# A change to a kernel

A Trainium2 kernel in raw Bass. Each change is traced through the code before it is run; then its result is given, and at the end why.

## The inputs

From the reference program:

~~~python
D_MODEL = 1024
BATCH = 1
SEQ = 256
DEPTH = 2
CHUNK = 64
Q_BLOCK = 128
ROPE_THETA = 500000.0
EPS = 1e-6
A_HEADS = 4
A_HEAD_DIM = 128
A_ROT = A_HEAD_DIM // 4
IDX_HEADS = 8
IDX_DIM = 64
IDX_ROT = IDX_DIM // 4
TOPK_MAX = 256
B_HEADS = 4
B_NOPE = 128
B_ROPE = 64
B_V = 128
B_Q_RANK = 256
B_KV_RANK = 128
C_HEADS = 4
C_HEAD_DIM = 128
C_LEFT_CHUNKS = 8
C_BAND = (C_LEFT_CHUNKS + 1) * CHUNK
REL_CLIP = 128
N_BRANCH = 3
A_QW = A_HEADS * A_HEAD_DIM
B_OUT = B_HEADS * B_V
C_W = C_HEADS * C_HEAD_DIM
IN_SIZES = (A_QW, A_HEAD_DIM, A_HEAD_DIM, IDX_HEADS * IDX_DIM, IDX_DIM, IDX_HEADS,
            B_Q_RANK, B_KV_RANK, B_ROPE, C_W, C_W, C_W, N_BRANCH * D_MODEL)
N_IN = (A_QW + 2 * A_HEAD_DIM + IDX_HEADS * IDX_DIM + IDX_DIM + IDX_HEADS
        + B_Q_RANK + B_KV_RANK + B_ROPE + 3 * C_W + N_BRANCH * D_MODEL)
N_GROUPS = 4
EXPERTS_PER_GROUP = 8
N_EXPERTS = N_GROUPS * EXPERTS_PER_GROUP
TOP_K_EXPERT = 2
D_EXPERT = 256
_drawn_inputs = setup_inputs
def setup_inputs(seed: int = 0) -> dict:
    key = jax.random.key(seed)
    ks = jax.random.split(key, 24)
    L = DEPTH
    f32 = jnp.float32
    def nrm(k, shape, fan):
        return jax.random.normal(k, shape, f32) * (fan ** -0.5)
    def gain(k, shape):
        return 1.0 + 0.05 * jax.random.normal(k, shape, f32)
    return {
        "x": jax.random.normal(ks[0], (BATCH, SEQ, D_MODEL), f32),
        "attn_norm_g": gain(ks[1], (L, D_MODEL)),
        "w_in": nrm(ks[2], (L, D_MODEL, N_IN), D_MODEL),
        "b_q_norm_g": gain(ks[3], (L, B_Q_RANK)),
        "b_w_uq": nrm(ks[4], (L, B_Q_RANK, B_HEADS * (B_NOPE + B_ROPE)), B_Q_RANK),
        "b_kv_norm_g": gain(ks[5], (L, B_KV_RANK)),
        "b_w_ukv": nrm(ks[6], (L, B_KV_RANK, B_HEADS * (B_NOPE + B_V)), B_KV_RANK),
        "c_rel_bias": 0.2 * jax.random.normal(ks[7], (L, C_HEADS, 2 * REL_CLIP + 1), f32),
        "w_proj_a": nrm(ks[8], (L, A_QW, D_MODEL), A_QW),
        "w_proj_b": nrm(ks[9], (L, B_OUT, D_MODEL), B_OUT),
        "w_proj_c": nrm(ks[10], (L, C_W, D_MODEL), C_W),
        "w_out": nrm(ks[11], (L, D_MODEL, D_MODEL), D_MODEL),
        "ffn_norm_g": gain(ks[12], (L, D_MODEL)),
        "w_group": nrm(ks[13], (L, D_MODEL, N_GROUPS), D_MODEL),
        "b_group": 0.01 * jax.random.normal(ks[14], (L, N_GROUPS), f32),
        "w_router": nrm(ks[15], (L, D_MODEL, N_EXPERTS), D_MODEL),
        "b_router": 0.01 * jax.random.normal(ks[16], (L, N_EXPERTS), f32),
        "w_gate": nrm(ks[17], (L, N_EXPERTS, D_MODEL, D_EXPERT), D_MODEL),
        "w_up": nrm(ks[18], (L, N_EXPERTS, D_MODEL, D_EXPERT), D_MODEL),
        "w_down": nrm(ks[19], (L, N_EXPERTS, D_EXPERT, D_MODEL), D_EXPERT),
        "final_norm_g": gain(ks[20], (D_MODEL,)),
    }
def setup_inputs(seed=0):
    import zlib
    import numpy as np
    out = dict(_drawn_inputs(seed))
    spreads = {}
    factors = {'b_q_norm_g': 4.706, 'b_group': 2.835}
    for name, (base, spread) in spreads.items():
        noise = np.random.default_rng([zlib.crc32(name.encode()), seed]).standard_normal(out[name].shape)
        drawn = base * np.exp(spread * noise) if base else spread * noise
        out[name] = __import__('jax').numpy.asarray(drawn.astype(out[name].dtype))
    for name, factor in factors.items():
        out[name] = (out[name] * factor).astype(out[name].dtype)
    return out
~~~

## The kernel

This version passes the check below. Parts that the changes do not touch are left out, as marked.

~~~python
from contextlib import ExitStack
import numpy as np
import concourse.bass as bass
from concourse import mybir
F32 = mybir.dt.float32
U32 = mybir.dt.uint32
I32 = mybir.dt.int32
ALU = mybir.AluOpType
ACT = mybir.ActivationFunctionType
AX_X = mybir.AxisListType.X
P = 128
L = 2
D = 1024
T = 256
TT = T // P
KC = D // P
CHUNK = 64
EPS = 1e-6
H = 4
HD = 128
IH, ID = 8, 64
TOPK = 64
BQ, BKV, BR = 256, 128, 64
A_ROT, I_ROT = HD // 4, ID // 4
N_IN = 6408
REL = 128
G, EPG = 4, 8
E = G * EPG
FE = 256
SLOTS = 32
XG = P // SLOTS
NG = E // XG
LATE_FROM = SLOTS
SCORE_GATE = 9
NEG = -1.0e30
REPL = -3.0e38
O_AQ, O_KV, O_IQ, O_IK, O_IW = 0, 512, 768, 1280, 1344
O_BQ, O_BKV, O_BKR = 1352, 1608, 1736
O_CQ, O_CK, O_CV, O_GL = 1800, 2312, 2824, 3336
RING = 6
BLK = 4096
NT = 18
PER_SET = 6
PER_LAYER = NT + PER_SET * NG
TOKEN_BLOCKS = [(0, 512), (512, 1024), (1024, 1352), (1352, 1800)]
B_CQ, B_CK, B_CV, B_GL, B_PROJ, B_WO = 4, 5, 6, 7, 13, 16
PROJ_ORDER = "cba"
SET_ORDER = [("gu", 0), ("gu", 1), ("gu", 2), ("gu", 3), ("d", 0), ("d", 2)]
GU_SLOT = [0, 1, 2, 3]
D_SLOT = [4, 4, 5, 5]
C_ID, C_U, C_ONE, C_M = 0, 128, 256, 384
C_CA, C_SA = 640, 640 + 2 * A_ROT
C_CI, C_SI = C_SA + 2 * A_ROT, C_SA + 2 * A_ROT + 2 * I_ROT
C_CB, C_SB = C_SI + 2 * I_ROT, C_SI + 2 * I_ROT + 2 * BR
C_IOTA = C_SB + 2 * BR
NCONST = C_IOTA + SLOTS
S_GA, S_GF, S_GQ, S_GKV, S_R = 0, KC, 2 * KC, 2 * KC + 2, 2 * KC + 3
NSMALL = S_R + KC * (G + E)
NUP = 2 * H * (HD + BR) + H * 2 * HD
def shape_constants():
    c = np.zeros((P, NCONST), np.float32)
    c[:, C_ID:C_ID + P] = np.eye(P)
    c[:, C_U:C_U + P] = np.triu(np.ones((P, P)), 1)
    c[:, C_ONE:C_ONE + P] = 1.0
    c[:CHUNK, C_M + 3 * CHUNK:C_M + 4 * CHUNK] = NEG
    for rot, oc, os in ((A_ROT, C_CA, C_SA), (I_ROT, C_CI, C_SI), (BR, C_CB, C_SB)):
        pos = np.arange(T, dtype=np.float32)
        inv = np.float32(500000.0) ** (-np.arange(0, rot, 2, dtype=np.float32) / np.float32(rot))
        ang = pos[:, None] * inv[None, :].astype(np.float32)
        cos, sin = np.cos(ang), np.sin(ang)
        for tt in range(TT):
            r = slice(tt * P, tt * P + P)
            c[:, oc + tt * rot:oc + (tt + 1) * rot] = np.concatenate([cos[r], cos[r]], 1)
            c[:, os + tt * rot:os + (tt + 1) * rot] = np.concatenate([-sin[r], sin[r]], 1)
    c[:, C_IOTA:C_IOTA + SLOTS] = np.arange(SLOTS)
    c[:, C_IOTA + LATE_FROM:C_IOTA + SLOTS] = -5.0
    return c
class Signal:
    def __init__(self, ctx, nc, name, per, unit=1):
        self.sem = ctx.enter_context(nc.semaphore(name))
        self.name, self.per, self.unit, self.sent = name, per, unit, 0
    def by(self, ins, times=1):
        ins.then_inc(self.sem, self.unit)
        self.sent += times
    def need(self, eng, l, n=None):
        n = self.per if n is None else n
        value = (l * self.per + n) * self.unit
        eng.wait_ge(self.sem, value)
class Steps:
    def __init__(self, ctx, nc, name):
        self.sem = ctx.enter_context(nc.semaphore(name))
        self.base, self.count = 0, 0
    def by(self, ins):
        ins.then_inc(self.sem, 1)
        self.count += 1
    def wait(self, eng):
        eng.wait_ge(self.sem, self.base + self.count)
    def then(self, eng, *instructions):
        for ins in instructions:
            self.by(ins)
        self.wait(eng)
def build(nc, a):
    FORI = True
    ctx = ExitStack()
    with ctx:
        def sb(name, shape, dt=F32):
            return ctx.enter_context(nc.sbuf_tensor(name, shape, dt))
        def sig(name, per, unit=1):
            return Signal(ctx, nc, name, per, unit)
        ps = ctx.enter_context(nc.psum_tensor("ps", [P, 8, 512], F32))
        ring = sb("ring", [P, RING, BLK])
        x = sb("x", [P, TT, D])
        xn = sb("xn", [P, TT, D])
        hT = sb("hT", [P, KC, T])
        cst = sb("cst", [P, NCONST])
        small = sb("small", [P, L, NSMALL])
        rbias = sb("rbias", [P, L, G + E])
        wup = sb("wup", [P, NUP])
        cbias = sb("cbias", [P, H, T])
        gates = sb("gates", [P, 3 * KC, T])
        aqT = sb("aqT", [P, H, T])
        keysT = sb("keysT", [P, 2, T])
        iqT = sb("iqT", [P, IH // 2, T])
        bcqT = sb("bcqT", [P, 2, T])
        bckvT = sb("bckvT", [P, T])
        qnT = sb("qnT", [P, H, T])
        knT = sb("knT", [P, H, T])
        qrT = sb("qrT", [P, 2, T])
        krT = sb("krT", [P, T])
        vB = sb("vB", [P, TT, H * HD])
        cqT = sb("cqT", [P, H, T])
        ckT = sb("ckT", [P, H, T])
        cv = sb("cv", [P, TT, H * HD])
        zkv = sb("zkv", [P, TT, 2 * HD])
        st = sb("st", [P, 64])
        st8 = sb("st8", [P, 8])
        flag = sb("flag", [P, 1], I32)
        gf = gates[:].rearrange("p c t -> p (c t)")
        zaq = gf[:, 0:1024].rearrange("p (a n) -> p a n", a=TT)
        ziq = gf[:, 1024:2048].rearrange("p (a n) -> p a n", a=TT)
        zb = gf[:, 2048:2816].rearrange("p (a n) -> p a n", a=TT)
        zik = gf[:, 2816:3072].rearrange("p (a s n) -> p a s n", a=TT, s=2)
        zkr = gf[:, 3072:3328].rearrange("p (a s n) -> p a s n", a=TT, s=2)
        ziw = gf[:, 3328:3344].rearrange("p (a n) -> p a n", a=TT)
        score = gf[:, SCORE_GATE * 512:SCORE_GATE * 512 + 512].rearrange("p (a n) -> p a n", a=TT)
        logits = iqT[:].rearrange("p s t -> p s t")
        xnf = xn[:].rearrange("p a d -> p (a d)")
        probsT = xnf[:, 0:1024].rearrange("p (k h q) -> p k h q", k=2, h=H)
        rope1 = xnf[:, 1024:1536]
        rope2 = xnf[:, 1536:2048]
        probs = xnf[:, 1024:2048].rearrange("p (h k) -> p h k", h=H)
        relu = xnf[:, 1024:2048].rearrange("p (b n) -> p b n", b=2)
        zqr = xnf[:, 0:512].rearrange("p (a n) -> p a n", a=TT)
        mixT = xnf.rearrange("p (c t) -> p c t", c=KC)
        sel = gf[:, 0:2048].rearrange("p (a n) -> p a n", a=TT)
        selwT = gf[:, 2048:4096].rearrange("p (g t) -> p g t", g=NG)
        xg = gf[:, 4096:5120].rearrange("p (k s) -> p k s", k=KC)
        yg = gf[:, 5120:6144].rearrange("p d -> p d")
        cf = ckT[:].rearrange("p h t -> p (h t)")
        selw = vB[:].rearrange("p a n -> p (a n)")
        selw1 = knT[:].rearrange("p h t -> p (h t)")
        selws = [selw, selw1]
        sw = cf[:, 0:256]
        hid = cf[:, 256:512]
        th = cf[:, 512:768]
        hidT = cf[:, 768:1024].rearrange("p (f s) -> p f s", f=2)
        cvf = cv[:].rearrange("p a n -> p (a n)")
        lg = cvf[:, 0:72].rearrange("p (a n) -> p a n", a=TT)
        g8 = cvf[:, 72:88].rearrange("p (a n) -> p a n", a=TT)
        m8 = cvf[:, 88:104].rearrange("p (a n) -> p a n", a=TT)
        i8 = cvf[:, 104:120].rearrange("p (a n) -> p a n", a=TT).bitcast(U32)
        prod = cvf[:, 120:184].rearrange("p (a n) -> p a n", a=TT)
        ein = cvf[:, 184:200].rearrange("p (a n) -> p a n", a=TT)
        e8 = cvf[:, 200:216].rearrange("p (a n) -> p a n", a=TT)
        j8 = cvf[:, 216:232].rearrange("p (a n) -> p a n", a=TT).bitcast(U32)
        fi = cvf[:, 232:240].rearrange("p (a n) -> p a n", a=TT)
        ohg = cvf[:, 240:248].rearrange("p (a n) -> p a n", a=TT)
        eg = cvf[:, 248:256].rearrange("p (a n) -> p a n", a=TT)
        rw = cvf[:, 256:272].rearrange("p (n a) -> p n a", a=TT)
        oh1 = cvf[:, 272:288].rearrange("p (a n) -> p a n", a=TT)
        oh2 = cvf[:, 288:304].rearrange("p (a n) -> p a n", a=TT)
        ce = cvf[:, 304:320].rearrange("p (a n) -> p a n", a=TT)
        comb = cvf[:, 320:384].rearrange("p (a n) -> p a n", a=TT)
        asg = cvf[:, 384:448].rearrange("p (a n) -> p a n", a=TT)
        rk = cvf[:, 448:512].rearrange("p (a n) -> p a n", a=TT)
        late = cvf[:, 512:576].rearrange("p (a n) -> p a n", a=TT)
        cnt = cvf[:, 576:577]
        thl = aqT[:].rearrange("p h t -> p (h t)")[:, 0:512].rearrange("p (a n) -> p a n", a=TT)
        hidl = cqT[:].rearrange("p h t -> p (h t)")[:, 0:512].rearrange("p (a n) -> p a n", a=TT)
        hidTl = cqT[:].rearrange("p h t -> p (h t)")[:, 512:1024].rearrange("p (f t) -> p f t", f=2)
        ident = cst[:, C_ID:C_ID + P]
        tri = cst[:, C_U:C_U + P]
        ones = cst[:, C_ONE:C_ONE + P]
        iota = cst[:, C_IOTA:C_IOTA + SLOTS]
        def mask_of(qt):
            return cst[:, C_M + P:C_M + 2 * P] if qt == 0 else cst[:, C_M:C_M + T]
        def keys(qt):
            return (qt + 1) * P
        consts_in = sig("consts_in", 0, 16)
        rbias_in = sig("rbias_in", 0, 16)
        fgain_in = sig("fgain_in", 0, 16)
        up_in = sig("up_in", 1, 16)
        cb_in = sig("cb_in", 1, 16)
# ... lines 204 to 234 left out
        o_sb = sig("o_sb", 6)
        gate_ps = sig("gate_ps", 12)
        gate_sb = sig("gate_sb", 12)
        proj_ps = sig("proj_ps", 12)
        proj_used = sig("proj_used", 12)
        wo_half = sig("wo_half", 1)
        wo_ps = sig("wo_ps", 4)
        cb_masked = sig("cb_masked", 1)
        route_ps = sig("route_ps", 1)
        gdiff_sb = sig("gdiff_sb", 2)
        gexp_sb = sig("gexp_sb", 2)
        asg_sb = sig("asg_sb", 1)
        rank_ps = sig("rank_ps", 1)
        flag_sb = sig("flag_sb", 1)
        sel_sb = sig("sel_sb", 2)
        selw_sb = sig("selw_sb", 2)
        selwT_ps = sig("selwT_ps", 4)
        selwT_sb = sig("selwT_sb", 4)
        gath_ps = sig("gath_ps", 2 * NG)
        xg_sb = sig("xg_sb", 2 * NG)
        gu_ps = sig("gu_ps", NG)
        tanh_sb = sig("tanh_sb", NG)
        silu_sb = sig("silu_sb", NG)
        hid_sb = sig("hid_sb", NG)
        hidT_ps = sig("hidT_ps", NG)
        hidT_sb = sig("hidT_sb", NG)
        down_ps = sig("down_ps", NG)
        yg_sb = sig("yg_sb", 2 * NG)
        sw_sb = sig("sw_sb", NG)
        comb_ps = sig("comb_ps", 2 * NG)
        x_added = sig("x_added", 4 + 4 * NG)
        late_gu_in = [sig(f"late_gu_in{l}", 0, 16) for l in range(L)]
        late_d_in = [sig(f"late_d_in{l}", 0, 16) for l in range(L)]
        late_gu_ps = [sig(f"late_gu_ps{l}", 0) for l in range(L)]
        late_tanh = [sig(f"late_tanh{l}", 0) for l in range(L)]
        late_silu = [sig(f"late_silu{l}", 0) for l in range(L)]
        late_hid = [sig(f"late_hid{l}", 0) for l in range(L)]
        late_hidT_ps = [sig(f"late_hidT_ps{l}", 0) for l in range(L)]
        late_hidT_sb = [sig(f"late_hidT_sb{l}", 0) for l in range(L)]
        late_added = [sig(f"late_added{l}", 0) for l in range(L)]
        late_done = [sig(f"late_done{l}", 0) for l in range(L)]
        out_ready = sig("out_ready", 0)
        out_done = sig("out_done", 0, 16)
        def slot(s):
            return ring[:, s, :]
        def slot_k(s, n, k=KC):
            return ring[:, s, 0:k * n].rearrange("p (k n) -> p k n", k=k)
        def freed(l, i):
            if i < 4:
                return tok_ps, l, 2 * i + 2
            if i in (B_CQ, B_CK):
                return ckq_ps, l, 2 * (i - B_CQ) + 2
            if i == B_CV:
                return cv_ps, l, 2
            if i < B_PROJ:
                return gate_ps, l, 2 * (i - B_GL) + 2
            if i < B_WO:
                return proj_ps, l, 4 * (i - B_PROJ) + 4
            if i == B_WO:
                return wo_half, l, 1
            if i == B_WO + 1:
                return wo_ps, l, 4
            g, s = divmod(i - NT, PER_SET)
            return (gu_ps if SET_ORDER[s][0] == "gu" else down_ps), l, g + 1
        def loop_sets(eng, body):
            body(0, True, False)
            if FORI:
                with eng.Fori(1, NG - 1) as g:
                    body(g, False, False)
            else:
                for g in range(1, NG - 1):
                    body(g, False, False)
            body(NG - 1, False, True)
        times = (NG - 2) if FORI else 1
        def rep(g):
            return times if not isinstance(g, int) else 1
        pool_const = sig("pool_const", 0)
        step = Steps(ctx, nc, "step")
        fgain = gf[:, 0:D]
        UNITS = [("c", 0), ("c", 1), ("b", 0), ("b", 1), ("a", 0), ("a", 1)]
        HEAD_AT = {"a": [0, 1, 2, 3], "b": [0, 2, 1, 3], "c": [0, 1, 2, 3]}
        PT_COUNT = [1, 3, 4, 6, 7, 9]
        SELW_BANKS = [2, 3, 6, 7]
        def copy_tokens(eng, l, tt, signal, copy):
            for i in range(4):
                tok_ps.need(eng, l, 2 * i + tt + 1)
                b = ps[:, (4 + 2 * i + tt) % 8, :]
                if i == 0:
                    moves = [(zaq[:, tt, :], b)]
                elif i == 1:
                    moves = [(zkv[:, tt, :], b[:, 0:256]), (ziq[:, tt, 0:256], b[:, 256:512])]
                elif i == 2:
                    moves = [(ziq[:, tt, 256:512], b[:, 0:256]), (zik[:, tt, 0, :], b[:, 256:320]),
                             (zik[:, tt, 1, :], b[:, 256:320]), (ziw[:, tt, :], b[:, 320:328])]
                else:
                    moves = [(zb[:, tt, :], b[:, 0:384]), (zkr[:, tt, 0, :], b[:, 384:448]),
                             (zkr[:, tt, 1, :], b[:, 384:448])]
                for dst, src in moves:
                    signal.by(copy(dst, src))
        def route(V, l):
            route_ps.need(V, l)
            step.then(V, V.tensor_tensor(lg, ps[:, 4, 0:2 * (G + E)].rearrange("p (a n) -> p a n", a=TT),
                                         rbias[:, l, :].unsqueeze(1).to_broadcast([P, TT, G + E]), ALU.add))
            step.then(V, V.memset(g8[:], REPL))
            step.then(V, V.tensor_copy(g8[:, :, 0:G], lg[:, :, 0:G]))
            step.then(V, *[V.max(m8[:, tt, :], g8[:, tt, :]) for tt in range(TT)])
            step.then(V, *[V.max_index(i8[:, tt, :], m8[:, tt, :], g8[:, tt, :]) for tt in range(TT)])
            step.then(V, V.tensor_copy(fi[:, :, 0:1], i8[:, :, 0:1]),
                      V.tensor_tensor(eg, lg[:, :, 0:G], m8[:, :, 0:1].to_broadcast([P, TT, G]), ALU.subtract))
            gdiff_sb.by(V.tensor_tensor(ohg, iota[:, 0:G].unsqueeze(1).to_broadcast([P, TT, G]),
                                        fi[:, :, 0:1].to_broadcast([P, TT, G]), ALU.is_equal))
            gdiff_sb.need(V, l, 1)
            step.then(V, *[V.tensor_tensor(prod[:, tt, :].rearrange("p (g e) -> p g e", g=G),
                                           lg[:, tt, G:G + E].rearrange("p (g e) -> p g e", g=G),
                                           ohg[:, tt, :].unsqueeze(2).to_broadcast([P, G, EPG]), ALU.mult)
                           for tt in range(TT)])
            step.then(V, *[V.tensor_reduce(ein[:, tt, :], prod[:, tt, :].rearrange("p (g e) -> p e g", g=G),
                                           AX_X, ALU.add) for tt in range(TT)])
            step.then(V, *[V.max(e8[:, tt, :], ein[:, tt, :]) for tt in range(TT)])
            step.then(V, *[V.max_index(j8[:, tt, :], e8[:, tt, :], ein[:, tt, :]) for tt in range(TT)])
            step.then(V, V.tensor_copy(fi[:, :, 1:3], j8[:, :, 0:2]))
            gdiff_sb.by(V.tensor_tensor(rw[:, 0, :], e8[:, :, 1], e8[:, :, 0], ALU.subtract))
            step.then(V, V.tensor_tensor(oh1, iota[:, 0:EPG].unsqueeze(1).to_broadcast([P, TT, EPG]),
                                         fi[:, :, 1:2].to_broadcast([P, TT, EPG]), ALU.is_equal),
                      V.tensor_tensor(oh2, iota[:, 0:EPG].unsqueeze(1).to_broadcast([P, TT, EPG]),
                                      fi[:, :, 2:3].to_broadcast([P, TT, EPG]), ALU.is_equal))
            step.then(V, V.tensor_tensor(ce, oh1, oh2, ALU.add))
            for tt in range(TT):
                last = V.tensor_tensor(asg[:, tt, :].rearrange("p (g e) -> p g e", g=G),
                                       ohg[:, tt, :].unsqueeze(2).to_broadcast([P, G, EPG]),
                                       ce[:, tt, :].unsqueeze(1).to_broadcast([P, G, EPG]), ALU.mult)
                if tt == 0:
                    step.then(V, last)
            asg_sb.by(last)
            gexp_sb.need(V, l, 2)
            step.then(V, V.tensor_reduce(rw[:, 2, :], eg, AX_X, ALU.add),
                      V.tensor_scalar(rw[:, 3, :], rw[:, 1, :], 1.0, None, ALU.add))
            step.then(V, V.tensor_tensor(rw[:, 4, :], rw[:, 2, :], rw[:, 3, :], ALU.mult))
            step.then(V, V.reciprocal(rw[:, 5, :], rw[:, 4, :]))
            step.then(V, V.tensor_scalar(rw[:, 6, :], rw[:, 5, :], 0.5, None, ALU.mult))
            step.then(V, V.tensor_tensor(rw[:, 7, :], rw[:, 6, :], rw[:, 1, :], ALU.mult))
            step.then(V, V.tensor_tensor(oh1, oh1, rw[:, 6, :].unsqueeze(2).to_broadcast([P, TT, EPG]), ALU.mult),
                      V.tensor_tensor(oh2, oh2, rw[:, 7, :].unsqueeze(2).to_broadcast([P, TT, EPG]), ALU.mult))
            step.then(V, V.tensor_tensor(ce, oh1, oh2, ALU.add))
            step.then(V, *[V.tensor_tensor(comb[:, tt, :].rearrange("p (g e) -> p g e", g=G),
                                           ohg[:, tt, :].unsqueeze(2).to_broadcast([P, G, EPG]),
                                           ce[:, tt, :].unsqueeze(1).to_broadcast([P, G, EPG]), ALU.mult)
                           for tt in range(TT)])
            rank_ps.need(V, l)
            asg_sb.need(V, l)
            step.then(V, V.scalar_tensor_tensor(rk, ps[:, 5, 0:2 * E].rearrange("p (a n) -> p a n", a=TT), 1.0,
                                                asg, ALU.add, ALU.mult))
            step.then(V, V.tensor_scalar(rk, rk, -1.0, None, ALU.add))
            for tt in range(TT):
                sel_sb.by(V.tensor_tensor(sel[:, tt, :].rearrange("p (e s) -> p e s", e=E),
                                          iota.unsqueeze(1).to_broadcast([P, E, SLOTS]),
                                          rk[:, tt, :].unsqueeze(2).to_broadcast([P, E, SLOTS]), ALU.is_equal))
            for tt in range(TT):
                sel_sb.need(V, l, tt + 1)
                selw_sb.by(V.tensor_tensor(selws[tt].rearrange("p (e s) -> p e s", e=E),
                                           sel[:, tt, :].rearrange("p (e s) -> p e s", e=E),
                                           comb[:, tt, :].unsqueeze(2).to_broadcast([P, E, SLOTS]), ALU.mult))
            step.then(V, V.tensor_scalar(late, rk, LATE_FROM - 0.5, None, ALU.is_gt),
                      V.tensor_reduce(cnt, ps[:, 5, 2 * E:3 * E], AX_X, ALU.max))
            step.then(V, V.tensor_tensor(late, late, comb, ALU.mult))
            flag_sb.by(V.tensor_scalar(flag[:], cnt, LATE_FROM + 0.5, None, ALU.is_gt))
        def if_late(eng, l, body):
            flag_sb.need(eng, l)
            any_late = eng.value_load(flag[0:1, 0:1], min_val=0, max_val=1)
            with eng.If(any_late > 0):
                body_start, each = body
                body_start()
                with eng.Fori(0, NG) as g:
                    for j in range(XG):
                        each(g, j)
        def late_stream(sp, l):
            def start():
                gu_ps.need(sp, l)
                down_ps.need(sp, l)
            def each(g, j):
                late_done[l].need(sp, 0, XG * g + (j + 1))
                i = g * PER_SET + (l * PER_LAYER + NT)
                src = a["stream"][bass.ds(i + GU_SLOT[j], 1)].rearrange("b p n -> p (b n)")
                sp.dma_start(ring[:, 0, :], src).then_inc(late_gu_in[l].sem, 16)
                src = a["stream"][bass.ds(i + D_SLOT[j], 1)].rearrange("b p n -> p (b n)")
                h = (j % 2) * BLK // 2
                sp.dma_start(ring[:, 1, 0:BLK // 2], src[:, h:h + BLK // 2]).then_inc(late_d_in[l].sem, 16)
            if_late(sp, l, (start, each))
        def late_products(pe, l):
            def start():
                down_ps.need(pe, l)
                pe.sem_inc(late_done[l].sem, 1)
            def each(g, j):
                e1 = XG * g + (j + 1)
                late_gu_in[l].need(pe, 0, e1)
                w = ring[:, 0, :].rearrange("p (k n) -> p k n", k=KC)
                for tt in range(TT):
                    for k in range(KC):
                        ins = pe.matmul(ps[:, tt, :], hT[:, k, tt * P:(tt + 1) * P], w[:, k, :],
                                        start=k == 0, stop=k == KC - 1)
                ins.then_inc(late_gu_ps[l].sem, 1)
                late_hid[l].need(pe, 0, TT * XG * g + TT * (j + 1))
                for f in range(2):
                    for tt in range(TT):
                        ins = pe.transpose(ps[:, 2, f * T + tt * P:f * T + (tt + 1) * P],
                                           hidl[:, tt, f * P:(f + 1) * P], ident)
                ins.then_inc(late_hidT_ps[l].sem, 1)
                late_hidT_sb[l].need(pe, 0, e1)
                late_d_in[l].need(pe, 0, e1)
                w = ring[:, 1, 0:BLK // 2].rearrange("p (f n) -> p f n", f=2)
                for tt in range(TT):
                    for half in range(2):
                        for f in range(2):
                            ins = pe.matmul(ps[:, 4 + 2 * tt + half, :], hidTl[:, f, tt * P:(tt + 1) * P],
                                            w[:, f, half * 512:(half + 1) * 512], start=f == 0, stop=f == 1)
                ins.then_inc(late_done[l].sem, 1)
            if_late(pe, l, (start, each))
        def late_tanhs(act, l):
            def each(g, j):
                e1 = XG * g + (j + 1)
                late_gu_ps[l].need(act, 0, e1)
                for tt in range(TT):
                    act.activation(thl[:, tt, :], ps[:, tt, 0:FE], ACT.Tanh, scale=0.5).then_inc(late_tanh[l].sem, 1)
                late_hidT_ps[l].need(act, 0, e1)
                act.activation(hidTl, ps[:, 2, :].rearrange("p (f t) -> p f t", f=2),
                               ACT.Copy).then_inc(late_hidT_sb[l].sem, 1)
            if_late(act, l, (lambda: None, each))
        def late_sums(V, l):
            def each(g, j):
                for tt in range(TT):
                    n = TT * XG * g + (TT * j + tt + 1)
                    late_tanh[l].need(V, 0, n)
                    V.scalar_tensor_tensor(thl[:, tt, :], thl[:, tt, :], 1.0, ps[:, tt, 0:FE],
                                           ALU.add, ALU.mult).then_inc(late_silu[l].sem, 1)
                    late_silu[l].need(V, 0, n)
                    w = late[:, tt, bass.ds(XG * g + j, 1)]
                    V.scalar_tensor_tensor(hidl[:, tt, :], thl[:, tt, :], w, ps[:, tt, FE:2 * FE],
                                           ALU.mult, ALU.mult).then_inc(late_hid[l].sem, 1)
                late_done[l].need(V, 0, XG * g + (j + 2))
                for n in range(4):
                    xs = x[:, n // 2, (n % 2) * 512:(n % 2 + 1) * 512]
                    ins = V.tensor_tensor(xs, xs, ps[:, 4 + n, :], ALU.add)
                    ins.then_inc(late_added[l].sem, 1)
                late_added[l].need(V, 0, 4 * XG * g + 4 * (j + 1))
            if_late(V, l, (lambda: None, each))
        block = ctx.enter_context(nc.Block())
        @block.sync
        def _(sp):
            sp.dma_start(x[:], a["x"].rearrange("b (t p) d -> p (b t) d", p=P)).then_inc(consts_in.sem, 16)
            sp.dma_start(cst[:], a["consts"]).then_inc(consts_in.sem, 16)
            sp.dma_start(small[:], a["small"].rearrange("l p n -> p l n")).then_inc(consts_in.sem, 16)
            stream = a["stream"]
            for l in range(L):
                for i in range(NT):
                    s = i % RING
                    if l or i >= RING:
                        j = l * PER_LAYER + i - RING
                        f, fl, fn = freed(j // PER_LAYER, j % PER_LAYER)
                        f.need(sp, fl, fn)
                    n = BLK
                    if i < len(TOKEN_BLOCKS):
                        n = KC * (TOKEN_BLOCKS[i][1] - TOKEN_BLOCKS[i][0])
                    slot_in[s].by(sp.dma_start(ring[:, s, 0:n], stream[l * PER_LAYER + i, :, 0:n]))
                def one_set(g, first, last):
                    for s, (kind, j) in enumerate(SET_ORDER):
                        if first:
                            f, fl, fn = freed(l, NT - PER_SET + s)
                            f.need(sp, fl, fn)
                        else:
                            (gu_ps if kind == "gu" else down_ps).need(sp, l, g)
                        i = g * PER_SET + (l * PER_LAYER + NT + s)
                        src = stream[bass.ds(i, 1)].rearrange("b p n -> p (b n)")
                        slot_in[s].by(sp.dma_start(ring[:, s, :], src), rep(g))
                loop_sets(sp, one_set)
                late_stream(sp, l)
            out_ready.need(sp, 0, 2)
            sp.dma_start(a["out"].rearrange("b (t p) d -> p (b t) d", p=P), xn[:]).then_inc(out_done.sem, 16)
            out_done.need(sp, 0, 1)
        @block.gpsimd
        def _(pool):
            pool.memset(st[:, 40:44], -0.5).then_inc(pool_const.sem, 1)
            pool_const.need(pool, 0, 1)
            pool.dma_start(rbias[:], a["rbias"].rearrange("l n -> (l n)").partition_broadcast(P)
                           .rearrange("p (l n) -> p l n", l=L)).then_inc(rbias_in.sem, 16)
            for l in range(L):
                if l:
                    b_ps.need(pool, l - 1)
                    logit_sb.need(pool, l - 1, 2)
                up_in.by(pool.dma_start(wup[:], a["up"][l]))
                cb_in.by(pool.dma_start(cbias[:].rearrange("p h t -> p (h t)"), a["rel"][l]))
                cb_in.need(pool, l)
                if not l:
                    consts_in.need(pool, 0, 3)
                for h in range(H):
                    cb_masked.by(pool.tensor_tensor(cbias[:, h, :], cbias[:, h, :], mask_of(1), ALU.add))
                for n, (lo, hi) in enumerate(((0, 2), (4, 8), (0, 2))):
                    var_ready.need(pool, l, n + 1)
                    rstd_ready.by(pool.tensor_tensor(st[:, lo + 8:hi + 8], st[:, lo:hi],
                                                     st[:, 40:40 + hi - lo], ALU.pow))
            var_ready.need(pool, L, 1)
            rstd_ready.by(pool.tensor_tensor(st[:, 8:10], st[:, 0:2], st[:, 40:42], ALU.pow))
            x_added.need(pool, L - 1)
            fgain_in.by(pool.dma_start(fgain, a["final_gain"].partition_broadcast(P)))
        @block.tensor
        def _(pe):
            def mm(out, lhsT, rhs, start=True, stop=True):
                return pe.matmul(out, lhsT, rhs, start=start, stop=stop)
            def slot_k(s, n, k=KC):
                return ring[:, s, 0:k * n].rearrange("p (k n) -> p k n", k=k)
            def arrived(l, i):
                slot_in[i % RING].need(pe, l, i // RING + 1)
            def turn_norm(l, half):
                for tt in range(TT):
                    xn_ready.need(pe, l, 2 * half + tt + 1)
                for k in range(KC):
                    for tt in range(TT):
                        o = (k % 2) * T + tt * P
                        ins = pe.transpose(ps[:, k // 2, o:o + P], xn[:, tt, k * P:(k + 1) * P], ident)
                    xnT_ps_inc(ins, k)
            def xnT_ps_inc(ins, k):
                if k % 2:
                    xnT_ps.by(ins)
            def tokens_by(bank, n, i, tt):
                w = slot_k(i % RING, n)
                for k in range(KC):
                    ins = mm(ps[:, bank, 0:n], hT[:, k, tt * P:(tt + 1) * P], w[:, k, :], k == 0, k == KC - 1)
                return ins
            def features_by(bank, i, m0):
                w = slot_k(i % RING, 512)
                for m in (m0, m0 + 1):
                    for k in range(KC):
                        ins = mm(ps[:, bank, (m - m0) * T:(m - m0 + 1) * T], w[:, k, m * P:(m + 1) * P],
                                 hT[:, k, :], k == 0, k == KC - 1)
                return ins
            def gather(l, g):
                for q in range(2):
                    n = 2 * g + q
                    if isinstance(g, int) and g == 0:
                        pass
                    else:
                        xg_sb.need(pe, l, n - 1)
                    for k in range(4 * q, 4 * q + 4):
                        for tt in range(TT):
                            ins = mm(ps[:, q, (k % 4) * P:(k % 4 + 1) * P], xn[:, tt, k * P:(k + 1) * P],
                                     sel[:, tt, bass.ds(g * P, P)], tt == 0, tt == TT - 1)
                    gath_ps.by(ins, rep(g))
            def gate_up(l, g, first):
                for j in range(XG):
                    slot_in[GU_SLOT[j]].need(pe, l, NT // RING + 1 + g)
                xg_sb.need(pe, l, 2 * g + 2)
                if not first:
                    hid_sb.need(pe, l, g)
                for k in range(KC):
                    for j in range(XG):
                        w = ring[:, GU_SLOT[j], :].rearrange("p (k n) -> p k n", k=KC)
                        ins = mm(ps[j * SLOTS:(j + 1) * SLOTS, 2, :], xg[:, k, j * SLOTS:(j + 1) * SLOTS],
                                 w[:, k, :], k == 0, k == KC - 1)
                gu_ps.by(ins, rep(g))
            def turn_hidden(l, g):
                hid_sb.need(pe, l, g + 1)
                for f in range(2):
                    ins = pe.transpose(ps[:, 3, f * P:(f + 1) * P], hid[:, f * P:(f + 1) * P], ident)
                hidT_ps.by(ins, rep(g))
            def down(l, g, first):
                hidT_sb.need(pe, l, g + 1)
                for s in sorted(set(D_SLOT)):
                    slot_in[s].need(pe, l, NT // RING + 1 + g)
                if not first:
                    yg_sb.need(pe, l, 2 * g)
                for half in range(2):
                    for f in range(2):
                        for j in range(XG):
                            w = ring[:, D_SLOT[j], :].rearrange("p (e f n) -> p e f n", e=2, f=2)
                            ins = mm(ps[j * SLOTS:(j + 1) * SLOTS, 4 + half, :],
                                     hidT[:, f, j * SLOTS:(j + 1) * SLOTS],
                                     w[:, j % 2, f, half * 512:(half + 1) * 512], f == 0, f == 1)
                down_ps.by(ins, rep(g))
            def combine(l, g, tt, times_):
                if tt == 0:
                    yg_sb.need(pe, l, 2 * g + 2)
                    sw_sb.need(pe, l, g + 1)
                x_added.need(pe, l, 4 * g + (4 + 2 * tt))
                for half in range(2):
                    ins = mm(ps[:, 6 + half, :], sw[:, tt * P:(tt + 1) * P], yg[:, half * 512:(half + 1) * 512])
                comb_ps.by(ins, times_)
            consts_in.need(pe, 0, 3)
            for l in range(L):
                turn_norm(l, 0)
                hT_dve.need(pe, l, 4)
                hT_act.need(pe, l, 4)
                for n in range(8):
                    i, tt = n // 2, n % 2
                    if tt == 0:
                        arrived(l, i)
                    tok_ps.by(tokens_by((4 + n) % 8, TOKEN_BLOCKS[i][1] - TOKEN_BLOCKS[i][0], i, tt))
                zdone = [1, 3, 7, 10]
                for n in range(4):
                    i = B_CQ + n // 2
                    if n % 2 == 0:
                        arrived(l, i)
                    (z_act if n % 2 == 0 else z_dve).need(pe, l, zdone[n // 2])
                    ckq_ps.by(features_by(4 + n, i, 2 * (n % 2)))
                arrived(l, B_CV)
                for tt in range(TT):
                    (z_act if tt == 0 else z_dve).need(pe, l, zdone[2])
                    cv_ps.by(tokens_by(tt, 512, B_CV, tt))
                z_act.need(pe, l, 10)
                z_dve.need(pe, l, 10)
                for n in range(4):
                    src = zaq if n < 2 else ziq
                    roped.need(pe, l, 1 if n < 2 else 3)
                    if n >= 2:
                        c_sb.need(pe, l, n - 1)
                    for h in range(4):
                        ins = pe.transpose(ps[:, 2 + n, h * P:(h + 1) * P], src[:, n % 2, h * P:(h + 1) * P], ident)
# ... lines 650 to 739 left out
                def turn_probs(u):
                    m, qt = UNITS[u]
                    probs_sb.need(pe, l, u + 1)
                    if u:
                        probsT_sb.need(pe, l, PT_COUNT[u - 1])
                    for kt in range(qt + 1):
                        for pos in range(H):
                            ins = pe.transpose(ps[:, 4 + kt, pos * P:(pos + 1) * P],
                                               probs[:, pos, kt * P:(kt + 1) * P], ident)
                        probsT_ps.by(ins)
                def values(u):
                    m, qt = UNITS[u]
                    probsT_sb.need(pe, l, PT_COUNT[u])
                    if u:
                        o_sb.need(pe, l, u)
                    for pos in range(H):
                        h = HEAD_AT[m][pos]
                        for kt in range(qt + 1):
                            v = {"a": zkv[:, kt, HD:2 * HD], "b": vB[:, kt, h * HD:(h + 1) * HD],
                                 "c": cv[:, kt, h * HD:(h + 1) * HD]}[m]
                            ins = mm(ps[:, 6, pos * P:(pos + 1) * P], v, probsT[:, kt, pos, :], kt == 0, kt == qt)
                    o_ps.by(ins)
# ... lines 762 to 834 left out
                def one_set(g, first, last):
                    gate_up(l, g, first)
                    if not first:
                        combine(l, g - 1, 0, rep(g))
                    if not last:
                        gather(l, g + 1)
                    if not first:
                        combine(l, g - 1, 1, rep(g))
                    turn_hidden(l, g)
                    down(l, g, first)
# ... lines 845 to 850 left out
            def copy(out, in_, scale=1.0):
                return act.activation(out, in_, ACT.Copy, scale=scale)
            def banks_hT(l, half):
                for k in range(KC // 2, KC):
                    xnT_ps.need(act, l, 4 * half + k // 2 + 1)
                    gain = small[:, l, (S_GF if half else S_GA) + k:(S_GF if half else S_GA) + k + 1]
                    hT_act.by(copy(hT[:, k, :], ps[:, k // 2, (k % 2) * T:(k % 2 + 1) * T], gain))
# ... lines 858 to 958 left out
        def _(dve):
            V = dve
            def copy(out, in_, scale=None):
                if scale is None:
                    return V.tensor_copy(out, in_)
                return V.tensor_scalar(out, in_, scale, None, ALU.mult)
            def mean_square(l, half):
                step.then(V, *[V.tensor_tensor_reduce(xn[:, tt, :], x[:, tt, :], x[:, tt, :], 1.0, 0.0,
                                                      ALU.mult, ALU.add, st[:, 2 + tt:3 + tt]) for tt in range(TT)])
                var_ready.by(V.tensor_scalar(st[:, 0:2], st[:, 2:4], 1.0 / D, EPS, ALU.mult, ALU.add))
            def norm(l, half):
                mean_square(l, half)
                rstd_ready.need(V, l, 3 if half else 1)
                for tt in range(TT):
                    xn_ready.by(V.tensor_scalar(xn[:, tt, :], x[:, tt, :], st[:, 8 + tt:9 + tt], None, ALU.mult))
                for k in range(KC // 2):
                    xnT_ps.need(V, l, 4 * half + k // 2 + 1)
                    gain = small[:, l, (S_GF if half else S_GA) + k:(S_GF if half else S_GA) + k + 1]
                    hT_dve.by(copy(hT[:, k, :], ps[:, k // 2, (k % 2) * T:(k % 2 + 1) * T], gain))
# ... lines 978 to 995 left out
            def heads(t, n):
                return t.rearrange("p a (n r) -> p a n r", n=n)
            def index_score(l, qt):
# ... lines 999 to 1001 left out
                for b in (range(2) if qt == 0 else range(2, 6)):
                    relu_sb.need(V, l, b + 1)
                    count = 4 if qt == 0 else 2
                    for m in range(count):
# ... lines 1006 to 1009 left out
                        if first:
                            ins = V.tensor_scalar(out, r, w, None, ALU.mult)
                        else:
                            ins = V.scalar_tensor_tensor(out, r, w, out, ALU.mult, ALU.add)
# ... lines 1014 to 1020 left out
            def top_keys(qt):
                out = score[:, qt, 0:keys(qt)]
                for _ in range(TOPK // 8):
                    step.then(V, V.max(st8[:], out))
                    step.then(V, V.match_replace(out, st8[:], out, REPL))
                step.then(V, V.tensor_scalar(out, out, REPL / 2, NEG, ALU.is_gt, ALU.mult))
# ... lines 1027 to 1053 left out
            for l in range(L):
# ... lines 1055 to 1062 left out
                rope(l, 4, zkr, 2, BR, C_CB, C_SB)
                step.then(V, V.tensor_scalar(ziw, ziw, float(IH ** -0.5 * ID ** -0.5), None, ALU.mult))
                junk = rope1[:, 0:BQ]
                roped.need(V, l, 5)
# ... lines 1067 to 1073 left out
                for n, (o, w) in enumerate(((0, BQ), (BQ, BKV))):
                    for tt in range(TT):
                        bn_ready.by(V.tensor_scalar(zb[:, tt, o:o + w], zb[:, tt, o:o + w],
                                                    st[:, 12 + 2 * n + tt:13 + 2 * n + tt], None, ALU.mult))
                turn_ps.need(V, l, 2)
                turn_dve.by(copy(aqT[:, :, P:2 * P], ps[:, 3, :].rearrange("p (h t) -> p h t", h=4)))
# ... lines 1080 to 1120 left out
                def hidden(g, first):
                    tanh_sb.need(V, l, g + 1)
                    silu_sb.by(V.scalar_tensor_tensor(th, th, 1.0, ps[:, 2, 0:FE], ALU.add, ALU.mult), rep(g))
                    if not first:
                        hidT_ps.need(V, l, g)
                    silu_sb.need(V, l, g + 1)
                    hid_sb.by(V.tensor_tensor(hid, th, ps[:, 2, FE:2 * FE], ALU.mult), rep(g))
                def gathered(g, n):
                    for q in range(2):
                        gath_ps.need(V, l, 2 * g + q + 1)
                        gain = small[:, l, S_GF + 4 * q:S_GF + 4 * q + 4].unsqueeze(2).to_broadcast([P, 4, P])
                        xg_sb.by(V.tensor_tensor(xg[:, 4 * q:4 * q + 4, :],
                                                 ps[:, q, :].rearrange("p (k s) -> p k s", k=4), gain, ALU.mult), n)
                def add_back(g, tt, n):
                    comb_ps.need(V, l, 2 * g + tt + 1)
                    for half in range(2):
                        xs = x[:, tt, half * 512:(half + 1) * 512]
                        x_added.need(V, l, 4 * g + (2 * tt + half + 1))
                        x_added.by(V.tensor_tensor(xs, xs, ps[:, 6 + half, :], ALU.add), n)
                gathered(0, 1)
                def one_set(g, first, last):
                    hidden(g, first)
                    if not first:
                        add_back(g - 1, 0, rep(g))
                    if not last:
                        gu_ps.need(V, l, g + 1)
                        gathered(g + 1, rep(g))
                    if not first:
                        add_back(g - 1, 1, rep(g))
# ... lines 1150 to 1160 left out
def blocks(w, k):
    return w.reshape(k, P, -1).transpose(1, 0, 2).reshape(P, -1)
def kernel(**inputs):
# ... lines 1164 to 1168 left out
    up = np.zeros((L, P, NUP), np.float32)
    for l in range(L):
# ... lines 1171 to 1191 left out
        up[l] = np.concatenate([blocks(i["b_w_uq"][l], 2), i["b_w_ukv"][l]], 1)
    at = np.minimum(P + np.arange(P)[:, None] - np.arange(T)[None, :], REL) + REL
    rel = i["c_rel_bias"][:, :, at].transpose(0, 2, 1, 3).reshape(L, P, H * T)
    arrays = {
# ... lines 1196 to 1200 left out
    a = {n: nc.dram_tensor(f"in_{n}", v.shape, mybir.dt.from_np(v.dtype), kind="ExternalInput").ap()
         for n, v in arrays.items()}
    a["out"] = nc.dram_tensor("out_dram", (1, T, D), F32, kind="ExternalOutput").ap()
# ... lines 1204 to 1207 left out
~~~

## The check

Each version is built for the chip and then run in the instruction-level simulator with its race detector on. The run must end, and the outputs must be finite and agree with the reference within bounds. A version can fail by a data race, a semaphore race, a deadlock, NaN or inf, wrong values, a read of memory that it has not written, or a refusal by the build. The simulator fills memory that was never written with NaN and refuses most reads of bytes that still belong to an earlier tile.

## Change 1, to the kernel above

~~~diff
--- before.py
+++ after.py
@@ -30,7 +30,7 @@
 SLOTS = 32
 XG = P // SLOTS
 NG = E // XG
-LATE_FROM = SLOTS
+LATE_FROM = 8
 SCORE_GATE = 9
 NEG = -1.0e30
 REPL = -3.0e38
@@ -402,11 +402,12 @@
             flag_sb.need(eng, l)
             any_late = eng.value_load(flag[0:1, 0:1], min_val=0, max_val=1)
             with eng.If(any_late > 0):
-                body_start, each = body
-                body_start()
+                start, each, end = body
+                start()
                 with eng.Fori(0, NG) as g:
                     for j in range(XG):
                         each(g, j)
+                end()
         def late_stream(sp, l):
             def start():
                 gu_ps.need(sp, l)
@@ -419,7 +420,7 @@
                 src = a["stream"][bass.ds(i + D_SLOT[j], 1)].rearrange("b p n -> p (b n)")
                 h = (j % 2) * BLK // 2
                 sp.dma_start(ring[:, 1, 0:BLK // 2], src[:, h:h + BLK // 2]).then_inc(late_d_in[l].sem, 16)
-            if_late(sp, l, (start, each))
+            if_late(sp, l, (start, each, lambda: late_done[l].need(sp, 0, E + 1)))
         def late_products(pe, l):
             def start():
                 down_ps.need(pe, l)
@@ -448,7 +449,7 @@
                             ins = pe.matmul(ps[:, 4 + 2 * tt + half, :], hidTl[:, f, tt * P:(tt + 1) * P],
                                             w[:, f, half * 512:(half + 1) * 512], start=f == 0, stop=f == 1)
                 ins.then_inc(late_done[l].sem, 1)
-            if_late(pe, l, (start, each))
+            if_late(pe, l, (start, each, lambda: None))
         def late_tanhs(act, l):
             def each(g, j):
                 e1 = XG * g + (j + 1)
@@ -458,7 +459,7 @@
                 late_hidT_ps[l].need(act, 0, e1)
                 act.activation(hidTl, ps[:, 2, :].rearrange("p (f t) -> p f t", f=2),
                                ACT.Copy).then_inc(late_hidT_sb[l].sem, 1)
-            if_late(act, l, (lambda: None, each))
+            if_late(act, l, (lambda: None, each, lambda: None))
         def late_sums(V, l):
             def each(g, j):
                 for tt in range(TT):
@@ -476,7 +477,7 @@
                     ins = V.tensor_tensor(xs, xs, ps[:, 4 + n, :], ALU.add)
                     ins.then_inc(late_added[l].sem, 1)
                 late_added[l].need(V, 0, 4 * XG * g + 4 * (j + 1))
-            if_late(V, l, (lambda: None, each))
+            if_late(V, l, (lambda: None, each, lambda: None))
         block = ctx.enter_context(nc.Block())
         @block.sync
         def _(sp):
~~~

### Trace

1. The hunks in order.
 - `LATE_FROM = 8`, formerly 32. It touches the `C_IOTA` columns of `cst`, the threshold for `late` and the threshold for `flag`. `SLOTS`, and every shape derived from it, stay the same.
 - `if_late` unpacks `start, each, end` and calls `end()` after the `Fori`, inside the `If`.
 - `late_stream` passes `late_done[l].need(sp, 0, E + 1)` as its end.
 - `late_products`, `late_tanhs` and `late_sums` pass an empty end.

2. The constant table. `c[:, C_IOTA + LATE_FROM:C_IOTA + SLOTS] = -5.0` now sets entries 8..31 to -5; entries 0..7 stay 0..7. Do the other readers of `iota` survive? `route` uses `iota[:, 0:G]` (0..3) and `iota[:, 0:EPG]` (0..7), both intact and with nothing to spare. In `sel`, `is_equal` compares with `rk`: ranks 0..7 match once, ranks of 8 and more match nothing, and an unassigned token has `rk` = (rank+1)*0-1 = -1, which is not -5. No false selection arises.

3. Do the two thresholds agree? `late` is `rk > 7.5`, so rank 8 onward. `flag` is `cnt > 8.5`, so a count of 9, whose highest rank is 8. They agree. There are 256 tokens with two experts each over 32 experts, a mean of 16, so some expert must exceed 8. The `If` is therefore certain to be taken in both layers, whereas 32 was rarely or never exceeded. The late path has to be traced as live code.

4. Arithmetic of the late path. `late` is multiplied by `comb`, which holds the factor 0.5 from `rw[:, 6, :]`. `thl` becomes (tanh(g/2)+1)*g and `hidl` is that times the late weight times up. The ordinary path forms (tanh+1)*g*u and weights it by `comb` through `selw`. The 0.5 appears once in each. The late input `hT` is `xn` with gain `S_GF` (`banks_hT` and the DVE half), the same product as `xg`. Tokens that are not late have weight 0. Each assignment is counted once.

5. Stream indices. For g=0, j=0..3, `GU_SLOT[j]` gives blocks 0..3 of the set; `D_SLOT` gives 4,4,5,5, with `h` = 0,2048,0,2048. The ordinary view `(e f n)` with e=2, f=2, n=1024 has 2048 columns per expert, so the half is right. For g=7 the block is l*66+18+42+5 = l*66+65, at most 131, inside 2*66 blocks. `late[:, tt, ds(4g+j)]` reaches 31, which is in bounds.

6. Counts of `late_done`. PE adds 1 in `start`, then one per expert. SP trip (0,0) needs 1; trip (3,2) needs 15, reached after 14 experts; trip (7,3) needs 32. V at (0,0) needs 2, at (7,3) needs 33. The new end needs E+1 = 33 with `per` 0 and unit 1. PE delivers exactly 1+32. No cycle: the last PE increment needs only the DMAs, `late_hid` and `late_hidT_sb`, none of which wait on `end`.

7. What does the new wait order? Layer 1's load of slot 0 uses `freed`, which gives `gu_ps` of layer 0's set 7, already reached before the late loads. Could that DMA overwrite `ring[:, 0, :]` while late matmuls read it? SP first executes `late_done` ≥ 33, and the increment is on the last down matmul. The Trainium skill (TensorE: Matmul & The Clock Gate) states that matmuls complete in program order, so reads of slots 0 and 1 are finished. The wait is inside the `If`, and the late DMAs are too.

8. DMA semaphores. One load per semaphore is in flight: the next needs `late_done`, and PE raised that after waiting 16*e1 on both `late_gu_in` and `late_d_in`. The first pair follows `gu_ps` and `down_ps` complete, so the ordinary readers of slots 0 and 1 are done. No two DMAs can fill one count.

9. Banks 0 and 1. The first late matmul follows `gate_up` of set 7, which waited for `xg_sb` 16, so the gather reads are over. On trip e+1 the same banks are overwritten after PE passed `late_hid` = 2e; each `late_hid` follows `late_silu`, which follows `late_tanh`. Example (0,1): `late_hid` 2 was waited in (0,0). For one `tt`, ACT reads its bank first and V only after `late_tanh` n = TT*XG*g+TT*j+tt+1; ACT may then be on the other bank. No bank collision appears.

10. Bank 2. Prior use is gate/up of set 7, read by ACT and V; `turn_hidden` waited `hid_sb` 8. Each late transpose set is read by ACT alone, and PE waits `late_hidT_sb` e1 before going on. `f*T + tt*P` fills 0..511, matching the `(f t)` view of `hidTl`.

11. Banks 4 to 7. At first entry, 4 and 5 were emptied before `combine` via `yg_sb`. Banks 6 and 7 hold the last combine, read by V adds. Does anything stop PE writing 6 and 7 too soon? PE's down matmuls wait on `late_hid`, raised by V after its own earlier adds in the queue; the V tail call lines are left out, so the placement of the last `add_back` is not seen. The Trainium skill calls the VectorE queue strict FIFO. On later trips, V waits `late_added` = 4*(4g+j+1) before the next `late_hid`; for (0,0) that is 4, for (7,3) it is 128.

12. `x` itself. The late add reads what add 33..36 of `x_added` wrote. Is there a same-engine read-after-write hazard? The skill's VectorE page warns that a dependent DVE op can read stale data without a semaphore. Before the first late add, V waits for `late_silu` twice on its own later instructions and for `late_done` 2, so several V instructions have completed in between. The hazard closes. `late_added` closes it between trips and before layer 1's `mean_square`.

13. Scratch. `thl` lies in `aqT`, `hidl` and `hidTl` in `cqT`. On trip e+1 ACT rewrites `thl` after `late_gu_ps` e+1, which PE raises after `late_hid` of e. V rewrites `hidl` after `late_tanh` e+1, behind PE's transposes of e. ACT rewrites `hidTl` after `late_hidT_ps` e+1, behind the down matmuls. Every byte is written before it is read: both `tt` halves, 256 columns each.

14. Layer boundary. Layer 1's `xn_ready` comes from V after `late_added`, so PE cannot write banks 0..3 or release new `hT` writes before that, and its own late reads of `hT` precede. `late` in `cv` is rewritten only after PE's later `cv_ps`. The pool's `fgain` DMA writes `gf[:, 0:1024]`, and the late path touches none of `gates`.

15. Other `if_late` callers. All four now pass triples; the unpack matches. `flag` is rewritten in layer 1 by V after PE, ACT and SP have each contributed to late work that V waited on, so their `value_load`s are past.

16. Forecast. No printed line gives a race, a missing count or a wrong index. The riskiest new access is layer 1's refill of ring slots 0 and 1 after the now certain late path; the line `late_done[l].need(sp, 0, E + 1)` closes it. Residual risk sits in the newly live dynamic loops and in the unseen tails around the `late_*` calls. A pass is expected.

Verdict before the run: it passes the check (chance of passing: 82 in 100).

### Result

The version passed the check.

## Why change 1 passed

A near version failed with a data race:

~~~text
RaceCondition: Single-core race (core 0)
WRITE(ring) without proper synchronization with prior op WRITE(ring) that updates late_gu_in0 to 512, but this WRITE only waited on late_gu_in0 >= 496. Both are SDMA packets (numbered per (queue, engine) ring, over the whole run, in the order their producers registered them): prior is packets on HWDGE queue of SP (qSPDynamicHW) engines 0,1,2,3,4,5,6,7,8,9,10,11,12,13,14,15 (#131 on engine 0); current is packets on HWDGE queue of SP (qSPDynamicHW) engines 0,1,2,3,4,5,6,7,8,9,10,11,12,13,14,15 (#133 on engine 0): same ring (engine 0), but no packet from #131 up to (not including) #133 carries DM [cut]
[cut]
~~~

From that version to this one:

~~~diff
--- before.py
+++ after.py
@@ -403,9 +403,10 @@
             any_late = eng.value_load(flag[0:1, 0:1], min_val=0, max_val=1)
             with eng.If(any_late > 0):
-                body_start, each = body
-                body_start()
+                start, each, end = body
+                start()
                 with eng.Fori(0, NG) as g:
                     for j in range(XG):
                         each(g, j)
+                end()
         def late_stream(sp, l):
             def start():
@@ -420,5 +421,5 @@
                 h = (j % 2) * BLK // 2
                 sp.dma_start(ring[:, 1, 0:BLK // 2], src[:, h:h + BLK // 2]).then_inc(late_d_in[l].sem, 16)
-            if_late(sp, l, (start, each))
+            if_late(sp, l, (start, each, lambda: late_done[l].need(sp, 0, E + 1)))
         def late_products(pe, l):
             def start():
@@ -449,5 +450,5 @@
                                             w[:, f, half * 512:(half + 1) * 512], start=f == 0, stop=f == 1)
                 ins.then_inc(late_done[l].sem, 1)
-            if_late(pe, l, (start, each))
+            if_late(pe, l, (start, each, lambda: None))
         def late_tanhs(act, l):
             def each(g, j):
@@ -459,5 +460,5 @@
                 act.activation(hidTl, ps[:, 2, :].rearrange("p (f t) -> p f t", f=2),
                                ACT.Copy).then_inc(late_hidT_sb[l].sem, 1)
-            if_late(act, l, (lambda: None, each))
+            if_late(act, l, (lambda: None, each, lambda: None))
         def late_sums(V, l):
             def each(g, j):
@@ -477,5 +478,5 @@
                     ins.then_inc(late_added[l].sem, 1)
                 late_added[l].need(V, 0, 4 * XG * g + 4 * (j + 1))
-            if_late(V, l, (lambda: None, each))
+            if_late(V, l, (lambda: None, each, lambda: None))
         block = ctx.enter_context(nc.Block())
         @block.sync
~~~

With `LATE_FROM = 8`, the mean load of 16 assignments per expert makes the late branch live. The weakest place is the end of that branch in layer 0. Layer 1's first load into slot 0 asks `freed` for index 60, which is `gu_ps` of set 7, and that was met before the late loads began. SP's last in-loop wait is `late_done` >= 32, which PE raises after expert 31, where it waited for `late_gu_in0` >= 31 * 16 = 496. The 32nd load takes that semaphore to 512.

The near version's message gives exactly these two values, for two writes of `ring` on SP's queue. The pair is therefore the last late load of slot 0 and, likely, layer 1's first load. The lines that differ add `end()` and `late_done[l].need(sp, 0, E + 1)`. The value 33 comes from the last down matmul, behind PE's waits for 512 on both late load semaphores and behind its reads of slots 0 and 1.

The deciding rule, from the message and the Trainium skill's DMA page, is that two DMA writes of the same bytes are not ordered by sharing a queue, so before the second the issuing engine needs a wait that shows the first complete. The passing kernel has the same gap with `LATE_FROM = SLOTS`. It was likely protected because no expert passed 32, so the late loads did not run.

On a chip. No chip run of this version is shown, and a pass in the simulator leaves that open.

The trace in hindsight. The forecast was right. Step 7 decided it: `gu_ps` of set 7 is already reached, and `late_done` >= 33 alone holds back the refill. It argued from PE's reads of the slot, while the message names the two writes; its wait and step 8's 16*e1 waits cover both. Step 6's counts recompute: 1, 15, 32 and 33, with 1 + 32 increments. Step 11 rested on left-out lines for the last `add_back`, and step 16 kept doubt about the tails around the late calls; the pass settles both for the simulator only. Step 3's "rarely or never exceeded" is a guess for the old threshold.

To carry over. When a threshold change makes a conditional path live, compare the last in-loop wait of its loader with the number of loads it issues, and check what the next load into the same slot waits for after the branch.
